# A change to a kernel

A Trainium2 kernel in Tile. Each change is traced through the code before it is run; then its result is given, and at the end why.

## The inputs

From the reference program:

~~~python
D_MODEL = 1024
BATCH = 1
SEQ = 256
DEPTH = 1
DEC_BATCH = 1
DEC_SEQ = 2048
PAST_LEN = 128
GRID_W = 64
HEAD_DIM = 64
EPS = 1e-6
NA_HEADS = 4
NA_WIN_ROWS = 8
NA_WIN_COLS = 16
NA_QCOLS = 16
NA_KCOLS = 32
S5_WIDTH = 256
S5_GROUP = 16
S5_GROUPS = S5_WIDTH // S5_GROUP
S5_STATE = 64
S5_DT_MIN = 1e-3
S5_DT_MAX = 1e-1
GQA_Q_HEADS = 4
GQA_KV_HEADS = 2
GQA_BLOCK = 128
ROPE_THETA = 10000.0
ROPE_AXIS_DIM = HEAD_DIM // 2
HGRN_HEADS = 4
HGRN_DK = 64
HGRN_DV = 64
HGRN_CHUNK = 64
MEM_TOKENS = 256
XA_HEADS = 4
XA_HEAD_DIM = 64
XA_W = XA_HEADS * XA_HEAD_DIM
D_FF = 2816
CONV_W = 3
NA_W = NA_HEADS * HEAD_DIM
GQA_W = GQA_Q_HEADS * HEAD_DIM
GQA_KV_W = GQA_KV_HEADS * HEAD_DIM
HGRN_KW = HGRN_HEADS * HGRN_DK
HGRN_W = HGRN_HEADS * HGRN_DV
MIX_W = NA_W + S5_WIDTH + GQA_W + HGRN_W
IN_SPLITS = (NA_W, NA_W, NA_W, S5_WIDTH, GQA_W, GQA_KV_W, GQA_KV_W, HGRN_KW, HGRN_KW, HGRN_KW, HGRN_W, HGRN_W)
IN_W = sum(IN_SPLITS)
~~~

The reference program's inputs, by name, type and shape:

~~~text
x_prompt: float32 [1, 256, 1024]
x_sample: float32 [1, 2048, 1024]
mem_prompt: float32 [1, 256, 1024]
mem_sample: float32 [1, 256, 1024]
norm_mix_w: float32 [1, 1024]
w_in: float32 [1, 1024, 2816]
na_rpb: float32 [1, 4, 15, 31]
s5_lambda_re: float32 [1, 2, 16, 64]
s5_lambda_im: float32 [1, 2, 16, 64]
s5_log_dt: float32 [1, 2, 16]
s5_b_re: float32 [1, 2, 16, 64, 16]
s5_b_im: float32 [1, 2, 16, 64, 16]
s5_c_re: float32 [1, 2, 16, 16, 64]
s5_c_im: float32 [1, 2, 16, 16, 64]
s5_d: float32 [1, 256]
s5_glu_w: float32 [1, 256, 256]
s5_glu_b: float32 [1, 256]
gqa_q_norm_w: float32 [1, 64]
gqa_k_norm_w: float32 [1, 64]
hgrn_lower_bound: float32 [1, 256]
mix_out_norm_w: float32 [1, 1024]
w_out: float32 [1, 1024, 1024]
norm_xattn_w: float32 [1, 1024]
norm_mem_w: float32 [1, 1024]
xattn_w_q: float32 [1, 1024, 256]
xattn_w_kv: float32 [1, 1024, 512]
xattn_w_o: float32 [1, 256, 1024]
norm_ffn_w: float32 [1, 1024]
ffn_w_up: float32 [1, 1024, 5632]
ffn_conv_w: float32 [1, 3, 2816]
ffn_conv_b: float32 [1, 2816]
ffn_w_down: float32 [1, 2816, 1024]
final_norm_w: float32 [1024]
~~~

## The kernel

This version passes the check below. Parts that the changes do not touch are left out, as marked.

~~~python
import math
from contextlib import ExitStack
import numpy as np
import concourse.bacc as bacc
import concourse.bass as bass
import concourse.tile as tile
from concourse import mybir
from concourse.bass_utils import run_bass_kernel_spmd
from concourse.masks import make_identity
F32 = mybir.dt.float32
F32R = mybir.dt.float32r
I32 = mybir.dt.int32
# ... lines 13 to 16 left out
PSUM = bass.MemoryType.PSUM
DRAM = bass.MemoryType.DRAM
P = 128
T_S, T_P = 2048, 256
T = T_S + T_P
NB = T // P
D = 1024
KD = D // P
EPS = 1e-6
TG = 384
NTG = T // TG
BPG = TG // P
C_QA, C_KA, C_VA, C_UB, C_QC, C_KC, C_VC, C_QD, C_ZF, C_ZB, C_VD, C_GD = (
    0, 256, 512, 768, 1024, 1280, 1408, 1536, 1792, 2048, 2304, 2560)
W_ORDER = [("kv", C_KC), ("qc", C_QC), ("zf", C_ZF), ("zb", C_ZB), ("gd", C_GD),
           ("ub", C_UB), ("qd", C_QD), ("vd", C_VD), ("qa", C_QA), ("ka", C_KA), ("va", C_VA)]
NG = len(W_ORDER)
N_PRE = 5
D_FF = 2816
NF = D_FF // P
MEM = 512
# ... lines 38 to 40 left out
def f32(ap):
    return ap.bitcast(F32)
class K:
    def __init__(self, tc, io, ctx):
        self.tc = tc
        self.nc = tc.nc
        self.io = io
        self.const = ctx.enter_context(tc.tile_pool(name="const", bufs=1))
        self.dram = ctx.enter_context(tc.tile_pool(name="dram", bufs=1, space=DRAM))
        nc = self.nc
        self.ident = self.const.tile([P, P], F32, name="ident")
        make_identity(nc, self.ident)
        d = self.dram
        self.s = {}
        for n, shape in (
            ("qaT", [2, P, T]), ("kaT", [2, P, T]), ("va", [T, 256]),
            ("ub", [2, P, 8, 2, T // 16]),
            ("qT", [2, P, T]), ("ff", [2, P, T]), ("kf", [2, P, T]), ("fb", [2, P, T]), ("kb", [2, P, T]),
            ("vd", [T, 256]), ("sg", [T, 256]),
            ("qr", [T, 256]), ("kr", [T, 128]), ("vc", [T, 128]),
            ("mix", [T, D]), ("x2", [T, D]),
        ):
            self.s[n] = d.tile(shape, F32, name="s_" + n)
        self.hT = [[d.tile([P, KD, TG], F32, name=f"s_h{i}_{g}") for g in range(NTG)] for i in range(2)]
    def rsqrt(self, pool, v, n, tag):
# ... lines 66 to 74 left out
        for _ in range(3):
            nc.vector.tensor_tensor(out=t, in0=y, in1=y, op=ALU.mult)
            nc.vector.tensor_tensor(out=t, in0=t, in1=h, op=ALU.mult)
            nc.vector.scalar_tensor_tensor(out=y, in0=t, scalar=1.5, in1=y, op0=ALU.add, op1=ALU.mult)
        return y
    def split_weights(self, raw, hi, lo, cols, eng_lo):
        nc = self.nc
        for c in range(0, cols, 1024):
            w = min(1024, cols - c)
            nc.scalar.activation(out=hi[:, c:c + w], in_=raw[:, c:c + w], func=AF.Copy)
            eng_lo.tensor_tensor(out=lo[:, c:c + w], in0=raw[:, c:c + w], in1=f32(hi)[:, c:c + w],
                                 op=ALU.subtract)
    def mm3(self, out, lh, ll, rh, rl, first, last):
        mm = self.nc.tensor.matmul
# ... lines 89 to 94 stand in the diff
    sl = slice(col0, col0 + n)
    for c in range(KD):
        pt = psum.tile([P, n], F32, tag="tr", name="tr")
        for b, x in enumerate(xs):
            nc.tensor.transpose(pt[:, b * P:(b + 1) * P], x[:, c * P:(c + 1) * P], k.ident)
        nc.scalar.activation(out=hi[:, c, sl], in_=pt, func=AF.Copy, scale=w_sb[:, c:c + 1])
        nc.vector.scalar_tensor_tensor(out=lo[:, c, sl], in0=pt, scalar=w_sb[:, c:c + 1],
                                       in1=f32(hi)[:, c, sl], op0=ALU.mult, op1=ALU.subtract)
def rms_scale(k, xs, outs, xp, small, tag):
    nc = k.nc
    nb = len(xs)
# ... lines 106 to 113 left out
def load_split(k, wp, io_ap, bufs=2):
    nc = k.nc
    raw = wp.tile([P, KD, 256], F32, tag="raw", name="raw", bufs=1)
    nc.sync.dma_start(out=raw, in_=io_ap)
    wh = wp.tile([P, KD, 256], F32R, tag="wh", name="wh", bufs=bufs)
    wl = wp.tile([P, KD, 256], F32R, tag="wl", name="wl", bufs=bufs)
    fl = "p a b -> p (a b)"
    k.split_weights(raw.rearrange(fl), wh.rearrange(fl), wl.rearrange(fl), KD * 256, nc.gpsimd)
    return wh, wl
def stage_pre(k):
    nc, tc, io, s = k.nc, k.tc, k.io, k.s
    with ExitStack() as ctx:
        cp = ctx.enter_context(tc.tile_pool(name="a_c", bufs=1))
        wp = ctx.enter_context(tc.tile_pool(name="a_w", bufs=1))
        hp = ctx.enter_context(tc.tile_pool(name="a_h", bufs=2))
        xp = ctx.enter_context(tc.tile_pool(name="a_x", bufs=5))
        op = ctx.enter_context(tc.tile_pool(name="a_o", bufs=3))
        sm = ctx.enter_context(tc.tile_pool(name="a_s", bufs=2))
        pst = ctx.enter_context(tc.tile_pool(name="a_pt", bufs=2, space=PSUM))
        psm = ctx.enter_context(tc.tile_pool(name="a_pm", bufs=6, space=PSUM))
        w_sb = cp.tile([P, KD], F32, name="a_nw")
        nc.sync.dma_start(out=w_sb, in_=io["norm_mix"])
        qw = cp.tile([P, 64], F32, name="a_qw")
        nc.sync.dma_start(out=qw, in_=io["qn_w"])
        kw = cp.tile([P, 64], F32, name="a_kw")
        nc.sync.dma_start(out=kw, in_=io["kn_w"])
        cs = cp.tile([P, NB, 2, 32], F32, name="a_cs")
        nc.sync.dma_start(out=cs, in_=io["rope"])
        ws = None
        for tg in range(NTG):
            xs = []
            for b in range(BPG):
                xt = xp.tile([P, D], F32, tag="x", name="x")
                nc.sync.dma_start(out=xt, in_=io["x"][(tg * BPG + b) * P:(tg * BPG + b + 1) * P, :])
                xs.append(xt)
            if ws is None:
                ws = [load_split(k, wp, io["w_in"][j], bufs=N_PRE) for j in range(N_PRE)]
            hi = hp.tile([P, KD, TG], F32R, tag="hhi", name="hhi")
            lo = hp.tile([P, KD, TG], F32R, tag="hlo", name="hlo")
            rms_scale(k, xs, xs, xp, sm, "a")
            transpose_split(k, xs, hi, lo, w_sb, pst)
# ... lines 155 to 184 stand in the diff
    for m in range(2):
        ps = psm.tile([P, TG], F32, tag="mm", name="mm")
# ... lines 187 to 192 stand in the diff
                                  ps.rearrange("p (k h j) -> p k h j", h=2, j=8))
            nc.sync.dma_start(out=s["ub"][m, :, :, :, tg * (TG // 16):(tg + 1) * (TG // 16)], in_=ut)
            continue
        if nm in ("zf", "zb"):
            for sc, dst in ((1.0, "f"), (-1.0, "k")):
                o = op.tile([P, TG], F32, tag="o", name="o")
                nc.scalar.activation(out=o, in_=ps, func=AF.Sigmoid, scale=sc)
                nc.sync.dma_start(out=s[dst + nm[1]][m, :, tsl], in_=o)
            continue
        o = op.tile([P, TG], F32, tag="o", name="o")
        if nm == "qa":
            nc.vector.tensor_scalar(out=o, in0=ps, scalar1=0.125, scalar2=None, op0=ALU.mult)
        else:
            nc.vector.tensor_copy(o, ps)
        nc.sync.dma_start(out=s[{"qa": "qaT", "ka": "kaT", "qd": "qT"}[nm]][m, :, tsl], in_=o)
def in_proj_tm(k, nm, tg, hi, lo, wh, wl, op, sm, psm, qw, kw, cs):
    nc, s = k.nc, k.s
    o = op.tile([P, BPG, 256], F32, tag="ot", name="ot")
    for b in range(BPG):
        ps = psm.tile([P, 256], F32, tag="mm", name="mm")
# ... lines 213 to 218 stand in the diff
            nc.vector.tensor_tensor(out=o[:, b, :], in0=ps, in1=sig, op=ALU.mult)
        else:
            nc.vector.tensor_copy(o[:, b, :], ps)
    t0 = tg * TG
    def rows(t, c0=0, c1=256):
        return s[t][t0:t0 + TG, c0:c1].rearrange("(b p) c -> p b c", p=P)
    if nm in ("va", "vd", "gd"):
        nc.sync.dma_start(out=rows("sg" if nm == "gd" else nm), in_=o)
        return
    nh = 4 if nm == "qc" else 2
    if nm == "kv":
        nc.sync.dma_start(out=rows("vc", 0, 128), in_=o[:, :, 128:256])
    x = o[:, :, :nh * 64].rearrange("p b (h e) -> p b h e", e=64)
    w = qw if nm == "qc" else kw
    sq = op.tile([P, BPG, nh, 64], F32, tag="t1" + nm, name="sq", bufs=1)
    nc.scalar.activation(out=sq, in_=x, func=AF.Square)
    ss = sm.tile([P, BPG, nh], F32, tag="ss" + nm, name="ss")
# ... lines 236 to 238 left out
    r = k.rsqrt(sm, ssf, BPG * nh, "r" + nm).rearrange("p (b h) -> p b h", b=BPG)
    nc.vector.tensor_tensor(out=x, in0=x, in1=r.unsqueeze(3).to_broadcast([P, BPG, nh, 64]), op=ALU.mult)
    nc.gpsimd.tensor_tensor(out=x, in0=x, in1=w.unsqueeze(1).unsqueeze(1).to_broadcast([P, BPG, nh, 64]),
                            op=ALU.mult)
    tb = tg * BPG
    cos = cs[:, tb:tb + BPG, 0, :]
    sin = cs[:, tb:tb + BPG, 1, :]
    t1 = op.tile([P, BPG, nh, 2, 32], F32, tag="t1" + nm, name="t1", bufs=1)
    t2 = op.tile([P, BPG, nh, 2, 32], F32, tag="t2" + nm, name="t2", bufs=1)
    xh = x.rearrange("p b h (f e) -> p b h f e", f=2)
    for f in range(2):
        nc.vector.tensor_tensor(out=t1[:, :, :, f, :], in0=xh[:, :, :, f, :],
                                in1=cos.unsqueeze(2).to_broadcast([P, BPG, nh, 32]), op=ALU.mult)
        nc.gpsimd.tensor_tensor(out=t2[:, :, :, f, :], in0=xh[:, :, :, 1 - f, :],
                                in1=sin.unsqueeze(2).to_broadcast([P, BPG, nh, 32]), op=ALU.mult)
# ... lines 254 to 256 left out
    nc.sync.dma_start(out=rows("qr" if nm == "qc" else "kr", 0, nh * 64),
                      in_=t1.rearrange("p b h f e -> p b (h f e)"))
def na_rows():
    out = []
    for base, rows in ((0, T_S // GRID), (T_S // GRID, T_P // GRID)):
        win = min(8, rows)
        for r in range(rows):
            r0 = min(max(r - win // 2, 0), rows - win)
            out.append((base + r, base + r0, win, r0 - r + 7))
    return out
def stage_na(k, ctx, side=None):
    nc, tc, io, s = k.nc, k.tc, k.io, k.s
    NR = T // GRID
    ip = ctx.enter_context(tc.tile_pool(name="na_i", bufs=1, side=side))
    qp = ctx.enter_context(tc.tile_pool(name="na_q", bufs=2, side=side))
    wp = ctx.enter_context(tc.tile_pool(name="na_w", bufs=3, side=side))
    sm = ctx.enter_context(tc.tile_pool(name="na_s", bufs=4, side=side))
    ps_s = ctx.enter_context(tc.tile_pool(name="na_ps", bufs=2, space=PSUM, side=side))
    ps_t = ctx.enter_context(tc.tile_pool(name="na_pt", bufs=2, space=PSUM, side=side))
    ps_o = ctx.enter_context(tc.tile_pool(name="na_po", bufs=1, space=PSUM, side=side))
# ... lines 277 to 281 left out
    for hp in range(2):
        kt = ip.tile([P, T], F32, tag="kt", name="kt")
        nc.sync.dma_start(out=kt, in_=s["kaT"][hp])
        bt = ip.tile([P, 15, 64], F32, tag="bt", name="bt")
        nc.sync.dma_start(out=bt, in_=io["na_bias"][hp])
        cols = slice(P * hp, P * hp + P)
        ve = ip.tile([P, NB, P], F32, tag="ve", name="ve")
        nc.sync.dma_start(out=ve, in_=s["va"][:, cols].rearrange("(b p) c -> p b c", p=P))
        vo = ip.tile([P, NB - 1, P], F32, tag="vo", name="vo")
        nc.sync.dma_start(out=vo, in_=s["va"][64:T - 64, cols].rearrange("(b p) c -> p b c", p=P))
        rows = na_rows()
        for r4 in range(0, NR, 4):
            bd = bds[turn % 3]
            turn += 1
            for hs in (UP, DN):
                nc.sync.dma_start(out=bd[hs, :, hs], in_=s["qaT"][hp, hs, r4 * 64:r4 * 64 + 256]
# ... lines 298 to 301 left out
            for j in range(4):
                r, r0, win, dr0 = rows[r4 + j]
                n = win * 64
                ps = ps_s.tile([P, 512], F32, tag="s", name="s")
# ... lines 306 to 308 left out
                mx = sm.tile([P, 1], F32, tag="mx", name="mx")
                nc.vector.tensor_tensor_reduce(
                    sb[:, :n], bt[:, dr0:dr0 + win, :].rearrange("p a b -> p (a b)"), ps[:, :n],
                    scale=1.0, scalar=-3e38, op0=ALU.add, op1=ALU.max, accum_out=mx)
                nm = sm.tile([P, 1], F32, tag="nm", name="nm")
                nc.vector.tensor_scalar(out=nm, in0=mx, scalar1=-1.0, scalar2=None, op0=ALU.mult)
                pe = wp.tile([P, 512], F32, tag="pe", name="pe")
                nc.scalar.activation(out=pe[:, :n], in_=sb[:, :n], func=AF.Exp, bias=nm,
                                     accum_out=sums[:, j:j + 1])
                pt = ps_t.tile([P, 4, P], F32, tag="pt", name="pt")
                nt = n // P
                for i in range(nt):
                    nc.tensor.transpose(pt[:, i, :], pe[:, i * P:(i + 1) * P], k.ident)
                pT = wp.tile([P, 4, P], F32, tag="pT", name="pT")
                if j % 2 == 0:
                    nc.scalar.activation(out=pT[:, :nt], in_=pt[:, :nt], func=AF.Copy)
                else:
                    nc.vector.tensor_copy(pT[:, :nt], pt[:, :nt])
# ... lines 327 to 330 left out
            rs = sm.tile([P, 4], F32, tag="rs", name="rs")
            nc.vector.reciprocal(out=rs, in_=sums)
            for h in range(2):
                hs = slice(64 * h, 64 * h + 64)
                nc.vector.tensor_tensor(out=oa[hs], in0=po[hs, :, hs],
                                        in1=rs[hs, :].unsqueeze(2).to_broadcast([64, 4, 64]), op=ALU.mult)
            for h, hs in enumerate((UP, DN)):
                c0 = 128 * hp + 64 * h
                nc.sync.dma_start(out=s["mix"][r4 * 64:r4 * 64 + 256, c0:c0 + 64]
                                  .rearrange("(r q) c -> q r c", q=64), in_=oa[hs])
def stage_hgrn(k, ctx, side=None):
    nc, tc, io, s = k.nc, k.tc, k.io, k.s
    cp = ctx.enter_context(tc.tile_pool(name="hg_c", bufs=1, side=side))
    pp = ctx.enter_context(tc.tile_pool(name="hg_p", bufs=1, side=side))
    lp = ctx.enter_context(tc.tile_pool(name="hg_l", bufs=2, side=side))
    wp = ctx.enter_context(tc.tile_pool(name="hg_w", bufs=2, side=side))
    ps_a = ctx.enter_context(tc.tile_pool(name="hg_pa", bufs=2, space=PSUM, side=side))
    ps_b = ctx.enter_context(tc.tile_pool(name="hg_pb", bufs=1, space=PSUM, side=side))
    masks = cp.tile([P, 7, P], U32, name="hg_m")
    nc.sync.dma_start(out=masks, in_=io["hg_mask"])
    kz = [[cp.tile([P, TG], F32, name=f"kz{i}_{h}") for h in range(2)] for i in range(3)]
# ... lines 352 to 354 left out
    for hp in range(2):
        hgrn_pair(k, hp, masks, kz, pp, lp, wp, ps_a, ps_b)
def hgrn_pair(k, hp, masks, kz, pp, lp, wp, ps_a, ps_b):
    nc, s = k.nc, k.s
    cols = slice(P * hp, P * hp + P)
# ... lines 360 to 362 left out
    kv = pp.tile([P, 2, NB, 64], F32, tag="kvs", name="kvs")
# ... lines 364 to 370 left out
    for g in range(NTG):
        tsl = slice(g * TG, (g + 1) * TG)
        ld = {}
        for n, src in (("q", "qT"), ("f1", "ff"), ("k1", "kf"), ("f0", "fb"), ("k0", "kb")):
            ld[n] = lp.tile([P, TG], F32, tag="ld" + n, name="ld" + n)
            nc.sync.dma_start(out=ld[n], in_=s[src][hp, :, tsl])
# ... lines 377 to 381 left out
        qqs.append(qq)
        atts.append(att)
        kd = kz[turn[0] % 3]
        turn[0] += 1
        for h, hs in enumerate(heads):
# ... lines 387 to 394 left out
        while m <= 64:
# ... lines 396 to 398 left out
            ks = kz[turn[0] % 3]
            turn[0] += 1
            for h, hs in enumerate(heads):
                nc.scalar.activation(out=halves(ks[h][hs])[:, :, 0, :], in_=halves(kk[1][hs])[:, :, 0, :], func=AF.Copy)
                nc.scalar.activation(out=halves(ks[h][hs])[:, :, 1, :], in_=halves(kk[0][hs])[:, :, 1, :], func=AF.Copy)
            pa = ps_a.tile([P, 2, 4, P], F32, tag="pa", name="pa")
            def mixed(b):
                base = qq[:, 0, b * P:b * P + P]
                return bass.AP(tensor=base.tensor, offset=base.offset,
                               ap=[list(base.ap[0]), [2 * m, P // (2 * m)], [TG + m, 2], [1, m]])
# ... lines 409 to 431 left out
        for d in range(2):
            pt = ps_b.tile([P, BPG, P], F32, tag="pb", name="pt")
# ... lines 434 to 442 left out
    first, last = (0, T_S // P), (T_S // P - 1, NB - 1)
# ... lines 444 to 450 left out
    for g in range(NTG):
        sd = wp.tile([P, 2, BPG, P], F32, tag="sd", name="sd")
        nc.gpsimd.memset(sd, 0.0)
        c0, c1 = g * BPG, (g + 1) * BPG
# ... lines 455 to 492 left out
NK = T // 16
NKS = T_S // 16
def s5_tables(k, tp, bp):
    nc, io = k.nc, k.io
    V = nc.vector
    def t(name, shape=(P, G5)):
        return tp.tile(list(shape), F32, name="s5_" + name)
# ... lines 500 to 544 left out
    sn, cs = t("sn"), t("cs")
# ... lines 546 to 554 left out
        ts(cs, cs, a, op0=ALU.add)
# ... lines 556 to 592 left out
    V.reciprocal(out=den, in_=den)
    are, aim = asc[0][:, 1, :], asc[1][:, 1, :]
    ts(nre, are, -1.0, op0=ALU.add)
    cr, ci = t("cr"), t("ci")
# ... lines 597 to 627 left out
    while m < NKS:
        cmul(V, [a[:, :, m:2 * m] for a in rot], [a[:, :, 0:m] for a in rot],
             [x.unsqueeze(2).to_broadcast([P, G5, m]) for x in w], [x[:, :, :m] for x in rtm])
# ... lines 631 to 639 left out
def stage_s5(k, ctx, side=None):
# ... lines 641 to 643 left out
    tp = ctx.enter_context(tc.tile_pool(name="s5_t", bufs=1, side=side))
    bp = ctx.enter_context(tc.tile_pool(name="s5_b", bufs=1, side=side))
    b2 = ctx.enter_context(tc.tile_pool(name="s5_b2", bufs=2, side=side))
    psp = ctx.enter_context(tc.tile_pool(name="s5_ps", bufs=3, space=PSUM, side=side))
# ... lines 648 to 650 left out
def s5_batch(k, gb, tb, kts, bp, b2, psp):
# ... lines 652 to 665 left out
    cv = [tb["craw"][:, i, gs, :].unsqueeze(2).to_broadcast([P, n, 18, 16]) for i in range(2)]
    pv = [a[:, gs, :].unsqueeze(3).to_broadcast([P, n, 18, 16]) for a in tb["pc"]]
# ... lines 668 to 671 left out
    bv = [a[:, gs, 0:16].unsqueeze(3).to_broadcast([P, n, 16, 8]) for a in tb["bb"]]
    tg = [bp.tile([P, n, 16, 8], F32, tag=f"tmg{i}", name=f"bt{i}") for i in range(2)]
    for h in range(2):
        pv = [a[:, gs, 8 * h:8 * h + 8].unsqueeze(2).to_broadcast([P, n, 16, 8]) for a in tb["pb"]]
        cmul(G, [a[:, :, h] for a in ba], bv, pv, tg)
    kp = [psp.tile([P, 16, 16], F32, tag="ps", name="kp") for _ in range(2)]
# ... lines 678 to 690 left out
    for i in range(n):
        base = kts[gb, 32 * i:32 * i + 16, :]
        for z, m0 in enumerate((15, 23, 7)):
# ... lines 694 to 696 left out
    for i in range(n):
        pt = psp.tile([P, 2, 2, P], F32, tag="ps", name="pt")
        for h in range(2):
            for ri in range(2):
                nc.tensor.transpose(pt[:, h, ri, :], ba[ri][:, i, h].rearrange("p c j -> p (c j)"), k.ident)
        nc.scalar.activation(out=lb[:, i], in_=pt, func=AF.Copy)
    e = [b2.tile([P, n, NK], F32, tag=f"e{i}", name=f"e{i}") for i in range(2)]
    rho = bp.tile([P, n, NK], F32, tag="rho", name="rho")
    V.tensor_copy(rho, tb["rho"][:, gs].unsqueeze(2).to_broadcast([P, n, NK]))
# ... lines 706 to 710 left out
    px = [psp.tile([P, 2, 256], F32, tag="ps", name="px") for _ in range(2)]
# ... lines 712 to 736 left out
        py = psp.tile([P, 2, NK], F32, tag="ps", name="py")
# ... lines 738 to 748 left out
def stage_s5_glu(k, ctx, side=None):
    tc = k.tc
    gp = ctx.enter_context(tc.tile_pool(name="s5_g", bufs=1, side=side))
    g2 = ctx.enter_context(tc.tile_pool(name="s5_g2", bufs=2, side=side))
    psm = ctx.enter_context(tc.tile_pool(name="s5_pg", bufs=2, space=PSUM, side=side))
    pst = ctx.enter_context(tc.tile_pool(name="s5_pt", bufs=1, space=PSUM, side=side))
    s5_glu(k, k.yb, gp, g2, psm, pst)
def s5_glu(k, yb, gp, g2, psm, pst):
    nc, io, s = k.nc, k.io, k.s
# ... lines 758 to 764 left out
    for ct in range(2):
# ... lines 766 to 775 left out
        h.append(y)
    o = [gp.tile([P, T], F32, name=f"o{m}") for m in range(2)]
    for g in range(NTG):
        sl = slice(g * TG, (g + 1) * TG)
        for m in range(2):
            ps = psm.tile([P, TG], F32, tag="g", name="ps")
# ... lines 782 to 784 left out
            t = g2.tile([P, TG], F32, tag="tg", name="tg")
# ... lines 786 to 793 left out
    for q in range(18):
        pt = pst.tile([P, 256], F32, tag="t", name="pt")
        for m in range(2):
            if q < 16:
                c0 = (q % 8) * 2 * NK + (q // 8) * NK
                src = o[m][:, c0:c0 + P]
            else:
                src = cp[:, m, q - 16].rearrange("p j k -> p (j k)")
            nc.tensor.transpose(pt[:, m * P:(m + 1) * P], src, k.ident)
        dst = ot[:, q, :] if q < 16 else op_[:, q - 16, :]
        nc.scalar.activation(out=dst, in_=pt, func=AF.Copy, scale=0.25)
    nc.sync.dma_start(out=s["mix"][0:T_S, 256:512].rearrange("(k q) c -> k q c", q=16), in_=ot)
    for hh in range(2):
        nc.sync.dma_start(out=s["mix"][T_S:T, 256:512].rearrange("(k h j) c -> h j k c", h=2, j=8)[hh],
                          in_=op_[:, hh, :])
def stage_gqa(k, ctx, side=None):
    nc, tc = k.nc, k.tc
    pp = ctx.enter_context(tc.tile_pool(name="gq_p", bufs=1, side=side))
# ... lines 812 to 833 stand in the diff
    for dup in range(2):
        nc.sync.dma_start(out=x[:, :n, dup, :], in_=src[b0 * P:(b0 + n) * P, c0:c0 + 64]
                          .rearrange("(b p) c -> p b c", p=P))
    pt = ps_t.tile([P, 4, P], F32, tag="t", name="pt")
    for b in range(n):
        nc.tensor.transpose(pt[:, b, :], x[:, b].rearrange("p a c -> p (a c)"), k.ident)
    return pt.rearrange("p a b -> p (a b)")[:, :n * P]
def gqa_keys(k, kv, pools):
    nc, s = k.nc, k.s
    pp, wp, sm, ps_m, ps_s, ps_o, ps_t = pools
    va = pp.tile([P, NB, P], F32R, tag="va", name="va")
    vb = pp.tile([P, NB, P], F32R, tag="vb", name="vb")
    nc.gpsimd.memset(f32(va)[:, :, 64:128], 1.0)
    nc.gpsimd.memset(f32(vb)[:, :, 64:128], 0.0)
    ks = pp.tile([P, T], F32R, tag="ks", name="ks")
    ka = pp.tile([P, T], F32R, tag="ka", name="ka")
    nc.gpsimd.memset(f32(ka)[DN, :], 0.0)
# ... lines 851 to 856 stand in the diff
        nc.vector.tensor_tensor(out=ka[UP, sl], in0=pf[UP], in1=f32(ks)[UP, sl], op=ALU.subtract)
    for b0 in range(0, NB, 6):
        vr = wp.tile([P, 6, 64], F32, tag="vr", name="vr", bufs=1)
        nc.sync.dma_start(out=vr, in_=s["vc"][b0 * P:(b0 + 6) * P, 64 * kv:64 * kv + 64]
                          .rearrange("(b p) c -> p b c", p=P))
# ... lines 862 to 868 stand in the diff
    q0, nq, k0, nk = chunk
# ... lines 870 to 891 stand in the diff
        m1 = sm.tile([P, 4], F32, tag="m1", name="m1")
# ... lines 893 to 898 stand in the diff
                         start=True, stop=True)
    nc.scalar.activation(out=qa[DN, :nq], in_=pb.rearrange("p a b -> p (a b)")[DN, :nq], func=AF.Copy, scale=-1.0)
    yield qs, qa
def gqa_main(k, kv, keys, h, chunk, prep, pools):
    nc, s = k.nc, k.s
    pp, wp, sm, ps_m, ps_s, ps_o, ps_t = pools
    q0, nq, k0, nk = chunk
    ks, ka, va, vb = keys
# ... lines 907 to 913 stand in the diff
        nc.tensor.matmul(ps[:, :nq], lhsT=ka[:, ksl], rhs=qa[:, :nq], start=False, stop=True)
        pe = wp.tile([P, 512], F32, tag="pe", name="pe")
        nc.scalar.activation(out=pe[:, :nq], in_=ps[:, :nq], func=AF.Exp)
        ph = wp.tile([P, 512], F32R, tag="ph", name="ph")
        nc.vector.tensor_copy(ph[:, :nq], pe[:, :nq])
# ... lines 919 to 941 stand in the diff
        wp = ctx.enter_context(tc.tile_pool(name="m_w", bufs=1))
        kt = wp.tile([P, 2, MEM], F32, name="m_kt")
        vt = wp.tile([P, MEM // P, 256], F32, name="m_vt")
        with ExitStack() as c2:
            mid_memory(k, kt, vt, c2)
        wts = {}
        with ExitStack() as c2:
            rp = c2.enter_context(tc.tile_pool(name="m_r", bufs=3))
            for n, kt_, cols in (("w_out", KD, D), ("xq", KD, 256), ("xo", 2, D)):
                hi = wp.tile([P, kt_, cols], F32R, name="m_h" + n)
                lo = wp.tile([P, kt_, cols], F32R, name="m_l" + n)
                step = 1024 // cols
                for i in range(0, kt_, step):
# ... lines 955 to 957 left out
                    k.split_weights(raw.rearrange(fl), hi[:, i:i + step].rearrange(fl),
                                    lo[:, i:i + step].rearrange(fl), 1024, nc.gpsimd)
                wts[n] = (hi, lo)
# ... lines 961 to 964 left out
        hp = ctx.enter_context(tc.tile_pool(name="m_h", bufs=1))
        xp = ctx.enter_context(tc.tile_pool(name="m_x", bufs=4))
        ap = ctx.enter_context(tc.tile_pool(name="m_a", bufs=2))
        sm = ctx.enter_context(tc.tile_pool(name="m_s", bufs=2))
        ps_t = ctx.enter_context(tc.tile_pool(name="m_pt", bufs=2, space=PSUM))
        ps_m = ctx.enter_context(tc.tile_pool(name="m_pm", bufs=2, space=PSUM))
        ps_s = ctx.enter_context(tc.tile_pool(name="m_ps", bufs=2, space=PSUM))
        for g in range(NTG):
            mid_group(k, g, wts, mw, xw, kt, vt, hp, xp, ap, sm, ps_t, ps_m, ps_s)
def mid_memory(k, kt, vt, ctx):
    nc, tc, io = k.nc, k.tc, k.io
    xp = ctx.enter_context(tc.tile_pool(name="mm_x", bufs=4))
    sm = ctx.enter_context(tc.tile_pool(name="mm_s", bufs=1))
    ps = ctx.enter_context(tc.tile_pool(name="mm_p", bufs=3, space=PSUM))
# ... lines 979 to 984 left out
    for b in range(MEM // P):
        x = xp.tile([P, D], F32, tag="x", name="x")
        nc.sync.dma_start(out=x, in_=io["mem"][b * P:(b + 1) * P, :])
        xs.append(x)
    rms_scale(k, xs, xs, xp, sm, "mm")
    for c in range(KD):
        pt = ps.tile([P, MEM], F32, tag="t", name="pt")
        for b, x in enumerate(xs):
            nc.tensor.transpose(pt[:, b * P:(b + 1) * P], x[:, c * P:(c + 1) * P], k.ident)
        nc.scalar.activation(out=mt[:, c, :], in_=pt, func=AF.Copy, scale=w[:, c:c + 1])
# ... lines 995 to 1005 left out
def mid_group(k, g, wts, mw, xw, kt, vt, hp, xp, ap, sm, ps_t, ps_m, ps_s):
    nc, io, s = k.nc, k.io, k.s
# ... lines 1008 to 1011 left out
    for b in range(BPG):
        x = xp.tile([P, D], F32, tag="mx", name="mx", bufs=3)
        nc.sync.dma_start(out=x, in_=s["mix"][rows[b], :])
        gt = ap.tile([P, 256], F32, tag="sg", name="sg", bufs=3)
        nc.sync.dma_start(out=gt, in_=s["sg"][rows[b], :])
# ... lines 1017 to 1020 left out
        xs.append(x)
        sgs.append(gt)
# ... lines 1023 to 1033 left out
    hi = hp.tile([P, KD, TG], F32R, tag="hi", name="hi")
    lo = hp.tile([P, KD, TG], F32R, tag="lo", name="lo")
    transpose_split(k, xs, hi, lo, mw, ps_t)
    x1 = []
    wh, wl = wts["w_out"]
    for b in range(BPG):
# ... lines 1040 to 1042 left out
        for n in range(2):
            ns = slice(512 * n, 512 * n + 512)
            ps = ps_m.tile([P, 512], F32, tag="m", name="ps")
            for c in range(KD):
                k.mm3(ps, hi[:, c, bs], lo[:, c, bs], wh[:, c, ns], wl[:, c, ns], c == 0, c == KD - 1)
            V.tensor_tensor(out=x[:, ns], in0=x[:, ns], in1=ps, op=ALU.add)
        x1.append(x)
    xn = [xp.tile([P, D], F32, tag="mx", name="xn", bufs=3) for _ in range(BPG)]
    rms_scale(k, x1, xn, xp, sm, "m1")
    hi = hp.tile([P, KD, TG], F32R, tag="hi", name="hi")
    lo = hp.tile([P, KD, TG], F32R, tag="lo", name="lo")
    transpose_split(k, xn, hi, lo, xw, ps_t)
    qt = ap.tile([P, 2, TG], F32, tag="qt", name="qt")
    wh, wl = wts["xq"]
    for m in range(2):
        ps = ps_m.tile([P, TG], F32, tag="m", name="ps")
        ms = slice(m * P, (m + 1) * P)
        for c in range(KD):
            k.mm3(ps, wh[:, c, ms], wl[:, c, ms], hi[:, c, :], lo[:, c, :], c == 0, c == KD - 1)
# ... lines 1062 to 1065 left out
    for m in range(2):
        pT = ap.tile([P, 2, 2, TG], F32, tag="pT", name="pT")
        for b in range(BPG):
            m0 = 0 if (g * BPG + b) * P < T_S else 256
            ps = ps_s.tile([P, 2, 512], F32, tag="s", name="ps")
            for h, hs in enumerate(heads):
                nc.tensor.matmul(ps[:, h, :256], lhsT=qt[hs, m, b * P:(b + 1) * P], rhs=kt[hs, m, m0:m0 + 256],
                                 start=True, stop=True)
            mx = sm.tile([P, 2], F32, tag="mx", name="mx")
            V.tensor_reduce(out=mx, in_=ps[:, :, :256], axis=AX.X, op=ALU.max)
            V.tensor_scalar(out=mx, in0=mx, scalar1=-1.0, scalar2=None, op0=ALU.mult)
            pe = ap.tile([P, 2, 256], F32, tag="pe", name="pe")
            su = sm.tile([P, 2], F32, tag="su", name="su")
            for h in range(2):
                nc.scalar.activation(out=pe[:, h, :], in_=ps[:, h, :256], func=AF.Exp, bias=mx[:, h:h + 1],
                                     accum_out=su[:, h:h + 1])
            V.reciprocal(out=su, in_=su)
# ... lines 1083 to 1085 left out
            pt = ps_t.tile([P, 2, 2, P], F32, tag="tr", name="pt")
            for h in range(2):
                for i in range(2):
                    nc.tensor.transpose(pt[:, h, i, :], pe[:, h, i * P:(i + 1) * P], k.ident)
            V.tensor_copy(pT[:, :, :, b * P:(b + 1) * P], pt)
        po = ps_m.tile([P, TG], F32, tag="m", name="po")
        b0 = 0
        while b0 < BPG:
            samp = (g * BPG + b0) * P < T_S
            b1 = b0
            while b1 < BPG and ((g * BPG + b1) * P < T_S) == samp:
                b1 += 1
            vb = 0 if samp else 2
            for h, hs in enumerate(heads):
                for i in range(2):
                    c0 = 128 * m + 64 * h
                    nc.tensor.matmul(po[hs, b0 * P:b1 * P], lhsT=vt[:, vb + i, c0:c0 + 64],
# ... lines 1103 to 1106 left out
    wh, wl = wts["xo"]
    for b in range(BPG):
        bs = slice(b * P, (b + 1) * P)
        for n in range(2):
            ns = slice(512 * n, 512 * n + 512)
            ps = ps_m.tile([P, 512], F32, tag="m", name="ps")
            for c in range(2):
                k.mm3(ps, oh[:, c, bs], ol[:, c, bs], wh[:, c, ns], wl[:, c, ns], c == 0, c == 1)
            V.tensor_tensor(out=x1[b][:, ns], in0=x1[b][:, ns], in1=ps, op=ALU.add)
        nc.sync.dma_start(out=s["x2"][rows[b], :], in_=x1[b])
SG = 768
# ... lines 1118 to 1120 left out
def stage_ffn(k):
    nc, tc, io = k.nc, k.tc, k.io
    with ExitStack() as ctx:
        cp = ctx.enter_context(tc.tile_pool(name="f_c", bufs=1))
        hp = ctx.enter_context(tc.tile_pool(name="f_h", bufs=1))
        xp = ctx.enter_context(tc.tile_pool(name="f_x", bufs=3))
        wp = ctx.enter_context(tc.tile_pool(name="f_w", bufs=3))
        up = ctx.enter_context(tc.tile_pool(name="f_u", bufs=6))
        ep = ctx.enter_context(tc.tile_pool(name="f_e", bufs=2))
        sm = ctx.enter_context(tc.tile_pool(name="f_s", bufs=1))
        ps_t = ctx.enter_context(tc.tile_pool(name="f_pt", bufs=1, space=PSUM))
        ps_u = ctx.enter_context(tc.tile_pool(name="f_pu", bufs=2, space=PSUM))
        ps_d = ctx.enter_context(tc.tile_pool(name="f_pd", bufs=3, space=PSUM))
# ... lines 1134 to 1141 left out
        for sg in range(NSG):
            ffn_group(k, sg, fw, cw, yw, edge, hp, xp, wp, up, ep, sm, ps_t, ps_u, ps_d)
def ffn_weights(k, wp, src, tag, bufs):
# ... lines 1145 to 1147 left out
    hi = wp.tile([P, 1024], F32R, tag=tag + "h", name=tag + "h", bufs=bufs)
    lo = wp.tile([P, 1024], F32R, tag=tag + "l", name=tag + "l", bufs=bufs)
    k.split_weights(raw, hi, lo, 1024, nc.gpsimd)
    return hi, lo
def ffn_group(k, sg, fw, cw, yw, edge, hp, xp, wp, up, ep, sm, ps_t, ps_u, ps_d):
    nc, io, s = k.nc, k.io, k.s
    V = nc.vector
    t0, t1 = sg * SG, sg * SG + SG
    hi = hp.tile([P, KD, SG + 2], F32R, tag="hi", name="hi")
    lo = hp.tile([P, KD, SG + 2], F32R, tag="lo", name="lo")
# ... lines 1158 to 1160 left out
    for c0 in (0, 4):
        pt = ps_t.tile([P, 4, P], F32, tag="tr", name="pt")
        for c in range(4):
            nc.tensor.transpose(pt[:, c, :], edge[:, (c0 + c) * P:(c0 + c + 1) * P], k.ident)
        for c in range(4):
            for i, col in ((0, 0), (1, SG + 1)):
                o = slice(col, col + 1)
                w = fw[:, c0 + c:c0 + c + 1]
                nc.scalar.activation(out=hi[:, c0 + c, o], in_=pt[:, c, i:i + 1], func=AF.Copy, scale=w)
                V.scalar_tensor_tensor(out=lo[:, c0 + c, o], in0=pt[:, c, i:i + 1], scalar=w,
                                       in1=f32(hi)[:, c0 + c, o], op0=ALU.mult, op1=ALU.subtract)
    for cond, col in ((sg == 0, 0), (sg == NSG - 1, SG + 1)):
        if cond:
            nc.gpsimd.memset(f32(hi)[:, :, col:col + 1], 0.0)
            nc.gpsimd.memset(f32(lo)[:, :, col:col + 1], 0.0)
    for g in range(SG // TG):
        xs = []
        for b in range(BPG):
# ... lines 1179 to 1181 left out
            xs.append(x)
        rms_scale(k, xs, xs, xp, sm, "fx")
        transpose_split(k, xs, hi, lo, fw, ps_t, col0=1 + g * TG)
    acc = hp.tile([P, BSG, D], F32, tag="acc", name="acc")
    nc.sync.dma_start(out=acc, in_=s["x2"][t0:t1, :].rearrange("(b p) c -> p b c", p=P))
    def up_part(f):
# ... lines 1188 to 1191 left out
        for c in range(SG // TG):
            q0 = c * TG
            pg = ps_u.tile([P, TG + 2], F32, tag="pg", name="pg")
            pa = ps_u.tile([P, TG], F32, tag="pa", name="pa")
            for j in range(KD):
                ws = slice(j * P, (j + 1) * P)
                k.mm3(pg, wg[0][:, ws], wg[1][:, ws], hi[:, j, q0:q0 + TG + 2], lo[:, j, q0:q0 + TG + 2],
                      j == 0, j == KD - 1)
            for j in range(KD):
                ws = slice(j * P, (j + 1) * P)
                k.mm3(pa, wa[0][:, ws], wa[1][:, ws], hi[:, j, q0 + 1:q0 + 1 + TG], lo[:, j, q0 + 1:q0 + 1 + TG],
# ... lines 1203 to 1206 left out
            cut = T_S - (t0 + q0)
            cut = cut if 0 < cut < TG else None
            for tap, off in ((0, 0), (2, 2)):
                if cut is None:
# ... lines 1211 to 1220 left out
            cs = slice(q0, q0 + TG)
            nc.scalar.activation(out=uh[:, cs], in_=gc, func=AF.Copy)
            nc.gpsimd.tensor_tensor(out=ul[:, cs], in0=gc, in1=f32(uh)[:, cs], op=ALU.subtract)
        return uh, ul
    def down_part(fs, us):
        ws = [ffn_weights(k, wp, io["w_down"][f], "d", 4) for f in fs]
        for b in range(BSG):
            bs = slice(b * P, (b + 1) * P)
            for n in range(2):
                ns = slice(512 * n, 512 * n + 512)
                pd = ps_d.tile([P, 512], F32, tag="pd", name="pd")
                for i in range(len(fs)):
                    k.mm3(pd, us[i][0][:, bs], us[i][1][:, bs], ws[i][0][:, ns], ws[i][1][:, ns],
# ... lines 1234 to 1237 left out
    for n in PARTS:
        fs = list(range(f0, f0 + n))
# ... lines 1240 to 1246 left out
    for b in range(BSG):
        junk = xp.tile([P, D], F32, tag="junk", name="junk", bufs=1)
        nc.scalar.activation(out=junk, in_=acc[:, b, :], func=AF.Square, accum_out=ss[:, b:b + 1])
    V.tensor_scalar(out=ss, in0=ss, scalar1=1.0 / D, scalar2=EPS, op0=ALU.mult, op1=ALU.add)
    r = k.rsqrt(sm, ss, BSG, "fy")
    for b in range(BSG):
        V.scalar_tensor_tensor(out=acc[:, b, :], in0=acc[:, b, :], scalar=r[:, b:b + 1], in1=yw, op0=ALU.mult,
                               op1=ALU.mult)
        nc.sync.dma_start(out=io["out"][t0 + b * P:t0 + b * P + P, :], in_=acc[:, b, :])
def build(tc, io):
    with ExitStack() as ctx:
# ... lines 1258 to 1265 stand in the diff
        stage_s5(k, c5, "right")
        stage_hgrn(k, ch, "left")
        c5.close()
        cl, cn = ExitStack(), ExitStack()
        stage_s5_glu(k, cl, "right")
        ch.close()
        stage_na(k, cn, "left")
        cl.close()
        cn.close()
        stage_mid(k)
        stage_ffn(k)
def host_layout(inp):
    a = {n: np.asarray(v) for n, v in inp.items()}
    io = {}
# ... lines 1280 to 1283 left out
    w_in = a["w_in"][0].reshape(KD, P, -1)
    io["w_in"] = np.stack([w_in[:, :, c:c + 256].transpose(1, 0, 2) for _, c in W_ORDER])
# ... lines 1286 to 1293 left out
    q, kc = np.arange(64)[:, None], np.arange(64)[None, :]
    c0 = np.clip(q - 8, 0, 48)
    inw = (kc >= c0) & (kc < c0 + 16)
    bias = a["na_rpb"][0][:, :, np.clip(kc - q, -15, 15) + 15]
# ... lines 1298 to 1320 left out
        io[n] = feat(a[src][0])
# ... lines 1322 to 1324 left out
        io[n] = rows(a[src][0])
# ... lines 1326 to 1334 left out
    io = {n: nc.dram_tensor("in_" + n, v.shape, mybir.dt.from_np(v.dtype), kind="ExternalInput").ap()
          for n, v in arrays.items()}
# ... lines 1337 to 1342 left out
~~~

## The check

Each version is built for the chip and then run in the instruction-level simulator with its race detector on. The run must end, and the outputs must be finite and agree with the reference within bounds. A version can fail by a data race, a semaphore race, a deadlock, NaN or inf, wrong values, a read of memory that it has not written, or a refusal by the build. The simulator fills memory that was never written with NaN and refuses most reads of bytes that still belong to an earlier tile. Tile gives a tile its slot at its first write; tiles of one tag take their slots in the order in which the code first writes them, while other ready work may be reordered; a deadlock over slots is found when the kernel is built.

## Change 1, to the kernel above

~~~diff
--- before.py
+++ after.py
@@ -89,6 +89,16 @@
         mm(out, lhsT=lh, rhs=rh, start=first, stop=False)
         mm(out, lhsT=lh, rhs=rl, start=False, stop=False)
         mm(out, lhsT=ll, rhs=rh, start=False, stop=last)
+def weave(main, filler):
+    owed = 0.0
+    for want in main:
+        owed += want
+        while owed > 0:
+            got = next(filler, None)
+            if got is None:
+                owed = -1e18
+            else:
+                owed -= got
 def transpose_split(k, xs, hi, lo, w_sb, psum, col0=0):
     nc = k.nc
     n = len(xs) * P
@@ -155,30 +165,35 @@
             nc.sync.dma_start(out=k.hT[0][tg], in_=f32(hi))
             nc.sync.dma_start(out=k.hT[1][tg], in_=f32(lo))
             for j in range(N_PRE):
-                in_proj(k, W_ORDER[j][0], tg, hi, lo, *ws[j], op, sm, psm, qw, kw, cs)
+                for _ in in_proj(k, W_ORDER[j][0], tg, hi, lo, *ws[j], op, sm, psm, qw, kw, cs):
+                    pass
 def in_proj(k, nm, tg, hi, lo, wh, wl, op, sm, psm, qw=None, kw=None, cs=None):
     if nm in ("qa", "ka", "ub", "qd", "zf", "zb"):
-        in_proj_fm(k, nm, tg, hi, lo, wh, wl, op, psm)
-    else:
-        in_proj_tm(k, nm, tg, hi, lo, wh, wl, op, sm, psm, qw, kw, cs)
+        return in_proj_fm(k, nm, tg, hi, lo, wh, wl, op, psm)
+    return in_proj_tm(k, nm, tg, hi, lo, wh, wl, op, sm, psm, qw, kw, cs)
 def stage_rest(k, ctx, side=None):
     nc, tc, io = k.nc, k.tc, k.io
     wp = ctx.enter_context(tc.tile_pool(name="r_w", bufs=2, side=side))
     hp = ctx.enter_context(tc.tile_pool(name="r_h", bufs=2, side=side))
     op = ctx.enter_context(tc.tile_pool(name="r_o", bufs=3, side=side))
     psm = ctx.enter_context(tc.tile_pool(name="r_pm", bufs=2, space=PSUM, side=side))
-    for sg in range(3):
-        hts = []
-        for tg in (2 * sg, 2 * sg + 1):
-            hi = hp.tile([P, KD, TG], F32R, tag="hhi", name="hhi")
-            lo = hp.tile([P, KD, TG], F32R, tag="hlo", name="hlo")
-            nc.sync.dma_start(out=f32(hi), in_=k.hT[0][tg])
-            nc.sync.dma_start(out=f32(lo), in_=k.hT[1][tg])
-            hts.append((tg, hi, lo))
-        for j in range(N_PRE, NG):
-            w = load_split(k, wp, io["w_in"][j])
+    def steps():
+        units = [(sg, j) for sg in range(3) for j in range(N_PRE, NG)]
+        w = load_split(k, wp, io["w_in"][N_PRE])
+        for i, (sg, j) in enumerate(units):
+            if j == N_PRE:
+                hts = []
+                for tg in (2 * sg, 2 * sg + 1):
+                    hi = hp.tile([P, KD, TG], F32R, tag="hhi", name="hhi")
+                    lo = hp.tile([P, KD, TG], F32R, tag="hlo", name="hlo")
+                    nc.sync.dma_start(out=f32(hi), in_=k.hT[0][tg])
+                    nc.sync.dma_start(out=f32(lo), in_=k.hT[1][tg])
+                    hts.append((tg, hi, lo))
+            nw = load_split(k, wp, io["w_in"][units[i + 1][1]]) if i + 1 < len(units) else None
             for tg, hi, lo in hts:
-                in_proj(k, W_ORDER[j][0], tg, hi, lo, *w, op, None, psm)
+                yield from in_proj(k, W_ORDER[j][0], tg, hi, lo, *w, op, None, psm)
+            w = nw
+    return steps()
 def in_proj_fm(k, nm, tg, hi, lo, wh, wl, op, psm):
     nc, s = k.nc, k.s
     tsl = slice(tg * TG, (tg + 1) * TG)
@@ -187,6 +202,9 @@
         for c in range(KD):
             w = slice(m * P, (m + 1) * P)
             k.mm3(ps, wh[:, c, w], wl[:, c, w], hi[:, c, :], lo[:, c, :], c == 0, c == KD - 1)
+            if c < KD - 1:
+                yield 480
+        yield 480
         if nm == "ub":
             ut = op.tile([P, 8, 2, TG // 16], F32, tag="o", name="ut")
             nc.vector.tensor_copy(ut.rearrange("p j h k -> p k h j"),
@@ -213,6 +231,7 @@
         bs = slice(b * P, (b + 1) * P)
         for c in range(KD):
             k.mm3(ps, hi[:, c, bs], lo[:, c, bs], wh[:, c, :], wl[:, c, :], c == 0, c == KD - 1)
+            yield 325
         if nm == "gd":
             sig = op.tile([P, 256], F32, tag="sig", name="sig")
             nc.scalar.activation(out=sig, in_=ps, func=AF.Sigmoid)
@@ -812,22 +831,43 @@
     wp = ctx.enter_context(tc.tile_pool(name="gq_w", bufs=3, side=side))
     sm = ctx.enter_context(tc.tile_pool(name="gq_s", bufs=2, side=side))
     ps_m = ctx.enter_context(tc.tile_pool(name="gq_pm", bufs=1, space=PSUM, side=side))
-    ps_s = ctx.enter_context(tc.tile_pool(name="gq_ps", bufs=2, space=PSUM, side=side))
+    ps_s = ctx.enter_context(tc.tile_pool(name="gq_ps", bufs=3, space=PSUM, side=side))
     ps_o = ctx.enter_context(tc.tile_pool(name="gq_po", bufs=1, space=PSUM, side=side))
     ps_t = ctx.enter_context(tc.tile_pool(name="gq_pt", bufs=1, space=PSUM, side=side))
     pools = (pp, wp, sm, ps_m, ps_s, ps_o, ps_t)
     chunks = [(c, 512, 0, T_S) for c in range(0, T_S, 512)] + [(T_S, T_P, T_S, T_P)]
-    for kv in range(2):
-        keys = gqa_keys(k, kv, pools)
-        units = [(h, ch) for h in range(2) for ch in chunks]
-        prep = list(gqa_prep(k, kv, keys, *units[0], pools))
-        for i, (h, ch) in enumerate(units):
-            nxt = gqa_prep(k, kv, keys, *units[i + 1], pools) if i + 1 < len(units) else iter(())
-            got = []
-            for _ in gqa_main(k, kv, keys, h, ch, prep[-1], pools):
-                got += [x for _, x in zip(range(1), nxt)]
-            got += list(nxt)
-            prep = got
+    def steps():
+        for kv in range(2):
+            keys = []
+            for x in gqa_keys(k, kv, pools):
+                keys = x or keys
+                yield 2000
+            units = [(h, ch) for h in range(2) for ch in chunks]
+            ready = []
+            for u in units[:2]:
+                for x in gqa_prep(k, kv, keys, *u, pools):
+                    if x:
+                        ready.append(x)
+                    yield 500
+            late = iter(())
+            for i, (h, ch) in enumerate(units):
+                nxt = gqa_prep(k, kv, keys, *units[i + 2], pools) if i + 2 < len(units) else iter(())
+                main = gqa_main(k, kv, keys, h, ch, ready.pop(0), pools)
+                for j, last in enumerate(main):
+                    if last:
+                        for _ in late:
+                            pass
+                        late = last
+                        break
+                    ready += [x for x in (next(nxt, None), next(nxt, None) if j % 4 == 3 else None) if x]
+                    if j >= 2:
+                        next(late, None)
+                    yield FILL
+                ready += [x for x in nxt if x]
+            for _ in late:
+                yield 500
+    return steps()
+FILL = 700
 def gqa_load_t(k, src, c0, b0, n, wp, ps_t):
     nc = k.nc
     x = wp.tile([P, 4, 2, 64], F32, tag="x", name="x", bufs=2)
@@ -851,6 +891,7 @@
     nc.gpsimd.memset(f32(ka)[64:65, :], 1.0)
     for b0 in range(0, NB, 4):
         n = min(4, NB - b0)
+        yield None
         pf = gqa_load_t(k, s["kr"], 64 * kv, b0, n, wp, ps_t)
         sl = slice(b0 * P, (b0 + n) * P)
         nc.scalar.activation(out=ks[:, sl], in_=pf, func=AF.Copy)
@@ -862,7 +903,7 @@
         nc.vector.tensor_copy(va[:, b0:b0 + 6, 0:64], vr)
         nc.vector.tensor_tensor(out=vb[:, b0:b0 + 6, 0:64], in0=vr, in1=f32(va)[:, b0:b0 + 6, 0:64],
                                 op=ALU.subtract)
-    return ks, ka, va, vb
+    yield ks, ka, va, vb
 def gqa_prep(k, kv, keys, h, chunk, pools):
     nc, s = k.nc, k.s
     pp, wp, sm, ps_m, ps_s, ps_o, ps_t = pools
@@ -870,22 +911,20 @@
     ks = keys[0]
     nqb = nq // P
     pf = gqa_load_t(k, s["qr"], 128 * kv + 64 * h, q0 // P, nqb, wp, ps_t)
-    qs = wp.tile([P, 512], F32R, tag="qs", name="qs", bufs=2)
-    qa = wp.tile([P, 512], F32R, tag="qa", name="qa", bufs=2)
+    qs = wp.tile([P, 512], F32R, tag="qs", name="qs")
+    qa = wp.tile([P, 512], F32R, tag="qa", name="qa")
     nc.scalar.activation(out=qs[:, :nq], in_=pf, func=AF.Copy, scale=0.125)
     nc.vector.scalar_tensor_tensor(out=qs[DN, :nq], in0=pf[DN], scalar=0.125, in1=f32(qs)[DN, :nq],
                                    op0=ALU.mult, op1=ALU.subtract)
     nc.scalar.activation(out=qa[UP, :nq], in_=pf[UP], func=AF.Copy, scale=0.125)
     yield None
-    half = min(1024, nk)
-    mx = sm.tile([P, 4, 2], F32, tag="mx", name="mx")
+    half = min(512, nk)
+    mx = sm.tile([P, 4, 4], F32, tag="mx", name="mx")
     for qb in range(nqb):
         for i, kc in enumerate(range(k0, k0 + nk, half)):
-            pm = ps_m.tile([P, 1024], F32, tag="m", name="pm")
-            for j in range(0, half, 512):
-                w = min(512, half - j)
-                nc.tensor.matmul(pm[:, j:j + w], lhsT=qs[:, qb * P:qb * P + P], rhs=ks[:, kc + j:kc + j + w],
-                                 start=True, stop=True)
+            pm = ps_m.tile([P, 512], F32, tag="m", name="pm")
+            nc.tensor.matmul(pm[:, :half], lhsT=qs[:, qb * P:qb * P + P], rhs=ks[:, kc:kc + half],
+                             start=True, stop=True)
             nc.vector.tensor_reduce(out=mx[:, qb, i:i + 1], in_=pm[:, :half], axis=AX.X, op=ALU.max)
             yield None
     if nk > half:
@@ -893,6 +932,7 @@
         nc.vector.tensor_reduce(out=m1[:, :nqb], in_=mx[:, :nqb], axis=AX.X, op=ALU.max)
     else:
         m1 = mx[:, :, 0]
+    yield None
     pb = ps_t.tile([P, 4, P], F32, tag="t", name="pb")
     for qb in range(nqb):
         nc.tensor.matmul(pb[DN, qb, :], lhsT=m1[:, qb:qb + 1].to_broadcast([P, 64]), rhs=k.ident,
@@ -907,7 +947,7 @@
     qs, qa = prep
     nqb, nkb = nq // P, nk // P
     po = ps_o.tile([P, 512], F32, tag="o", name="po")
-    for kb in range(nkb):
+    def scores(kb):
         ksl = slice(k0 + kb * P, k0 + kb * P + P)
         ps = ps_s.tile([P, 512], F32, tag="s", name="ps")
         nc.tensor.matmul(ps[:, :nq], lhsT=ks[:, ksl], rhs=qs[:, :nq], start=True, stop=False)
@@ -919,23 +959,32 @@
         pl = wp.tile([P, 512], F32R, tag="pl", name="pl")
         eng = nc.gpsimd if kb % 2 else nc.vector
         eng.tensor_tensor(out=pl[:, :nq], in0=pe[:, :nq], in1=f32(ph)[:, :nq], op=ALU.subtract)
+        return ph, pl
+    ahead = [scores(0), scores(1)]
+    for kb in range(nkb):
+        if kb + 2 < nkb:
+            ahead.append(scores(kb + 2))
+        yield None
+        ph, pl = ahead.pop(0)
         vt = (k0 + kb * P) // P
         nc.tensor.matmul(po[:, :nq], lhsT=va[:, vt, :], rhs=ph[:, :nq], start=kb == 0, stop=False)
         nc.tensor.matmul(po[:, :nq], lhsT=vb[:, vt, :], rhs=ph[:, :nq], start=False, stop=False)
         nc.tensor.matmul(po[:, :nq], lhsT=va[:, vt, :], rhs=pl[:, :nq], start=False, stop=kb == nkb - 1)
-        yield
     ou = wp.tile([P, 512], F32, tag="ou", name="ou", bufs=1)
     nc.scalar.activation(out=ou[:, :nq], in_=po[:, :nq], func=AF.Copy)
-    pt = ps_t.tile([P, 4, P], F32, tag="t", name="pt")
-    for qb in range(nqb):
-        nc.tensor.transpose(pt[:, qb, :], ou[:, qb * P:(qb + 1) * P], k.ident)
-    rs = sm.tile([P, 4], F32, tag="rs", name="rs")
-    nc.vector.reciprocal(out=rs[:, :nqb], in_=pt[:, :nqb, 64])
-    oc = wp.tile([P, 4, 64], F32, tag="oc", name="oc", bufs=2)
-    nc.vector.tensor_tensor(out=oc[:, :nqb], in0=pt[:, :nqb, 0:64],
-                            in1=rs[:, :nqb].unsqueeze(2).to_broadcast([P, nqb, 64]), op=ALU.mult)
-    c0 = 512 + 128 * kv + 64 * h
-    nc.sync.dma_start(out=s["mix"][q0:q0 + nq, c0:c0 + 64].rearrange("(b p) c -> p b c", p=P), in_=oc[:, :nqb])
+    def finish():
+        pt = ps_t.tile([P, 4, P], F32, tag="t", name="pt")
+        for qb in range(nqb):
+            nc.tensor.transpose(pt[:, qb, :], ou[:, qb * P:(qb + 1) * P], k.ident)
+        rs = sm.tile([P, 4], F32, tag="rs", name="rs")
+        nc.vector.reciprocal(out=rs[:, :nqb], in_=pt[:, :nqb, 64])
+        oc = wp.tile([P, 4, 64], F32, tag="oc", name="oc", bufs=2)
+        nc.vector.tensor_tensor(out=oc[:, :nqb], in0=pt[:, :nqb, 0:64],
+                                in1=rs[:, :nqb].unsqueeze(2).to_broadcast([P, nqb, 64]), op=ALU.mult)
+        c0 = 512 + 128 * kv + 64 * h
+        nc.sync.dma_start(out=s["mix"][q0:q0 + nq, c0:c0 + 64].rearrange("(b p) c -> p b c", p=P), in_=oc[:, :nqb])
+        yield None
+    yield finish()
 def stage_mid(k):
     nc, tc, io = k.nc, k.tc, k.io
     with ExitStack() as ctx:
@@ -1258,8 +1307,12 @@
         k = K(tc, io, ctx)
         stage_pre(k)
         cg, cr = ExitStack(), ExitStack()
-        stage_gqa(k, cg, "left")
-        stage_rest(k, cr, "right")
+        g = stage_gqa(k, cg, "left")
+        r = stage_rest(k, cr, "right")
+        with tc.manual_schedule(engines={mybir.EngineType.PE}):
+            weave(g, r)
+            for _ in r:
+                pass
         cg.close()
         cr.close()
         c5, ch = ExitStack(), ExitStack()
~~~

### Trace

1. Hunks in order.
- `weave` is new and pure Python: it pulls filler steps against a time debt.
- In `stage_pre`, `in_proj` now returns a generator and a loop drains it.
- `stage_rest` becomes `steps()`, loading weights one unit ahead (tags `raw`, `wh`, `wl`, `hhi`, `hlo`, `mm`).
- `in_proj_fm` and `in_proj_tm` yield between matmul groups.
- `stage_gqa`: `gq_ps` goes 2 to 3 bufs, and `steps()` prepares two units ahead and defers `finish`.
- `gqa_keys` yields.
- `gqa_prep`: `qs`/`qa` go to 3 bufs, `pm` becomes 512 wide, `mx` becomes [P,4,4], and there is a new yield before `pb`.
- `gqa_main`: `scores` runs two ahead, and a deferred `finish()` reads `ou` (1 buf) and uses tag `t`.
- `build`: `manual_schedule` on PE around `weave`, then a drain of `r`.

2. Is any generator never run? `stage_pre` has `for _ in in_proj(...): pass`. `stage_rest` has `yield from in_proj`. `build` weaves `g` to its end and then drains `r`. `gqa_keys`, `gqa_prep` and `gqa_main` are all iterated. `finish` runs its whole body on the first `next`, since its only yield is last. The bare `return` inside `in_proj_tm` merely ends that generator. All traced.

3. `weave` numbers: `g` yields 2000, 500 or `FILL` = 700, all numbers; `r` yields 480 or 325. With 700 owed, two 480 steps run, leaving -260. When `r` ends, `owed` becomes -1e18 and no more filler is pulled. `FILL` is a module global defined before `build` runs. Closed.

4. PSUM space. `pm` is [P,512] F32, 2048 bytes, one bank. `gq_pm` 1, `gq_ps` 3, `gq_po` 1, `gq_pt` 1 and `r_pm` 2 give 8. PSUM has eight banks of 2 KiB per partition, as the Trainium skill's "PSUM — Partial Sum Buffer" states. The pools of `stage_pre` sit in its own closed `with`. It fits exactly.
SBUF growth is two 2 KiB tiles plus a few bytes of `mx`. The visible tiles are about 76 KiB on the left and 105 KiB on the right, well under the usable 208.

5. The `rest` weights. Before the loop, `w` holds unit 0. At i=0, `nw` takes the second slot of `wh`/`wl`. At i=1, `nw` is unit 2 and needs unit 0's slot; the unit 0 matmuls were traced earlier by `yield from`, so the slot frees. At i=17, `nw` is None. `units[6]` is (1, N_PRE): the weight index is right and `hts` is rebuilt there. The new `hhi`/`hlo` need the two old pairs, whose readers are all earlier. The tiles in each unit match `j`.

6. Does interleaving break accumulation in `mm`? `in_proj_fm` yields between c=0 and c=7 while GQA matmuls start other groups. A `first_mm` clears bits over its own 2 KiB bank, per the same PSUM page. GQA pools have other banks, and each pool tile has a bank. Only one projection is open at a time, since `yield from` is sequential. The evacuation comes after the last matmul of its group. No clearing across groups.

7. Prep: `half = min(512, nk)`. For nk = 2048 four columns i = 0..3 fill `mx[:, qb, 0:4]` for four qb; the `m1` reduction reads exactly these. For the short chunk nk = 256, half = 256, so `nk > half` is false and `m1 = mx[:, :, 0]`; the columns qb 0 and 1 used were written. `pm[:, :half]` is one bank and fully written. `DN` negation of the same maximum is unchanged, so values stand.

8. Unit bookkeeping. Initially `ready` holds units 0 and 1. Main 0 pops 0, and `nxt` prepares 2. A full prep makes 1 + 16 + 1 + 1 = 19 yields; 16 main yields pull 16 plus 4 extra, so it completes; any remainder is taken by `ready += [x for x in nxt if x]`. Main 9 pops the last. `qs_2` has its own slot, and `qs_3` needs slot 0, whose last reader is main 0, traced earlier. Three buffers suffice.

9. `scores` ahead. `ahead` starts with 0 and 1; at kb=0 it adds 2, yields, then consumes 0. Three `ph` and three `pl` are live, equal to `gq_w` bufs 3. `scores(3)` comes after the po matmuls of kb 0, so its `ph` slot is freed by PE work earlier in the PE order. The `ps` of 3 needs only the exp of 0. At kb=15 nothing is added and stop is set. For nkb=2 `scores(0)` and `scores(1)` both exist and the loop adds none. No cycle.

10. Tag `t`, one slot. Do `pf`, `pb` and `pt` overlap? After `pf`, its three reads are traced before `yield None`. `pb` and its `qa` copy are traced without a yield between. `finish` writes `pt` and reads it within one `next`. So no `t` tile is open across a step, and fixed PE order never places another `t` writer between a `t` tile and its readers.

11. Tag `ou`, one slot, with a deferred reader: the serious question. In a full main, `late` runs at j=2, before the new `ou`. In main 4 (nkb=2), j reaches only 0 and 1, so `if j >= 2` never runs. Resuming then traces the write of `ou_4`, and only afterwards does `for _ in late: pass` trace the `finish_3` transposes reading `ou_3`. The write thus waits for readers traced later. Is there a cycle? Those transposes need `ou_3` (written), the PE work before them, and slot `t`. The last `t` user was `pf` of unit 6, read by ACT and DVE operations traced before `ou_4`; its `qs_6` slot came from `qs_3`, finished in main 3. The PE work before them is main 4's scores and po matmuls, prep 6's first steps and the filler's projection matmuls; po 4 needs `ou_3`'s copy, and none of this work needs `ou_4`. So `finish_3` needs nothing from `ou_4`, even if ACT keeps trace order. Then `ou_4` runs, and po 5 on PE comes after those transposes. The wait is finite, and the slot is held until all accessors of `ou_3` are done. Main 9 with `finish_8` has the same shape.

12. The kv boundary: the closing `for _ in late` traces `finish_9` before kv=1 keys. `ks`, `ka`, `va`, `vb` have one slot, and every kv=0 reader precedes. `keys = x or keys` receives a tuple from the last yield.

13. Legality: Pool's subtract reads SBUF `pe` and `ph` only. Transposes and reciprocal are moved unchanged. The body of `manual_schedule` is not shown, and nothing printed makes PE trace order impossible.

14. Weighing: no printed line yields a cycle, stale read or wrong value. The riskiest access is the new `ou_4` write before `finish_3`'s read; it is closed by `for _ in late: pass`, whose transposes depend on nothing after them. A slot deadlock there is the leading residual risk. Forecast: the version should pass.

Verdict before the run: it passes the check (chance of passing: 81 in 100).

### Result

The version passed the check.

## Why change 1 passed

A near version produced NaN or inf:

~~~text
NonfiniteError: s_mix_79 has 32768 nan elements, 25%
~~~

From that version to this one:

~~~diff
--- before.py
+++ after.py
@@ -856,4 +856,6 @@
                 for j, last in enumerate(main):
                     if last:
+                        for _ in late:
+                            pass
                         late = last
                         break
~~~

The easiest break is the short chunk's unit. With `(T_S, T_P, T_S, T_P)`, `nkb` is 2, so `gqa_main` yields None at j = 0 and 1, and at j = 2 yields `finish()`. `if last:` then breaks before `if j >= 2` is reached, so `next(late, None)` never runs in that unit. The pending `late` is the `finish` of the preceding chunk, rows 1536 to 2047.

`for _ in late: pass` runs it before `late = last`. Without those lines the assignment discards an unstarted generator, and its transposes and its DMA into `s["mix"]` are never traced. This is a rule of the code: a Python generator does nothing until iterated.

The near version differs only there. Units 4 and 9 of each `kv` overwrite the finishes of units 3 and 8, so all four heads lose 64 columns, 256 in all, for 512 rows. The message fits: 32768 at 25% means 131072 elements, likely one 128-row block of 1024 columns, of which 128 × 256 = 32768 were never written. The simulator's NaN fill shows it. The short chunk's own finish survives: unit 5's j = 2 runs finish 4, and the closing `for _ in late` runs finish 9.

On a chip. No chip run of this version is shown, and a pass in the simulator leaves that open.

The trace in hindsight. Step 11 decided it: in main 4 the loop body past the break runs only for j = 0 and 1, and `for _ in late: pass` traces the pending finish. Step 2's "All traced" depends on that line. The trace feared a slot deadlock over `ou` there; what the near run shows is a lost write, which the trace never spelled out. Recounted: 8 banks, 18 units, 19 prep yields against 20 pulls, -260 owed, about 76 and 102 KiB. Two details are off, without effect on the verdict. Step 4's 105 KiB counts the three `sig` buffers, which only `gd` makes, and `gd` is one of the first `N_PRE` entries done in `stage_pre`. Step 11's "j reaches only 0 and 1" is loose: j does reach 2 in main 4, where `if last:` breaks before `if j >= 2`. Step 13 rested on the unseen body of `manual_schedule`; the pass settles that doubt for the build, and also the `ou` deadlock, since a slot deadlock is found when the kernel is built.

To carry over. When a deferred output step is held in one variable and advanced only from a given trip of the next loop, run the shortest loop by hand and check that the held step is drained before it is overwritten.
